# A change to a kernel

A Trainium2 kernel in Tile. Each change is traced through the code before it is run; then its result is given, and at the end why.

## The inputs

From the reference program:

~~~python
D_MODEL = 1024
BATCH = 1
SEQ = 1024
DEPTH = 2
GRID_W = 64
CTX_LEN = 256
EPS = 1e-6
ROPE_THETA = 10000.0
F32 = jnp.float32
A_HEADS = 4
A_QK_DIM = 64
A_V_DIM = 2 * A_QK_DIM
A_WIDTH = A_HEADS * A_V_DIM
A_PROJ = 2 * (A_HEADS * 2 * A_QK_DIM) + A_WIDTH
Q_BLOCK = 128
B_HEADS = 8
B_HEAD = 64
B_WIDTH = B_HEADS * B_HEAD
B_DECAY_LORA = 64
B_AAA_LORA = 64
B_GATE_LORA = 128
B_GN_EPS = 64e-5
B_PROJ = 3 * B_WIDTH + B_DECAY_LORA + B_AAA_LORA + B_GATE_LORA
C_HEADS = 8
C_HEAD = 64
C_WIDTH = C_HEADS * C_HEAD
C_GROUPS = 2
C_REP = C_HEADS // C_GROUPS
C_STATE = 128
C_CONV = 5
C_CHUNK = 128
C_CONV_DIM = C_WIDTH + 2 * C_GROUPS * C_STATE
C_PROJ = C_WIDTH + C_CONV_DIM + 2 * C_HEADS
D_HEADS = 4
D_KEY = 64
D_VAL = 128
D_WIDTH = D_HEADS * D_VAL
D_GATE_LORA = 16
D_GATE_TAU = 16.0
D_CHUNK = 64
D_PROJ = 2 * D_HEADS * D_KEY + 2 * D_WIDTH + D_GATE_LORA
MLP_HIDDEN = 4 * D_MODEL
EVEN_IN = A_PROJ + B_PROJ
ODD_IN = C_PROJ + D_PROJ
MIX_WIDTH = A_WIDTH + B_WIDTH
~~~

The reference program's inputs, by name, type and shape:

~~~text
x: float32 [1, 1024, 1024]
c: float32 [1, 1024]
ctx: float32 [1, 256, 1024]
c_ctx: float32 [1024]
l0_mod_w: float32 [1024, 6144]
l0_mod_b: float32 [6144]
l0_norm1: float32 [1024]
l0_norm2: float32 [1024]
l0_w_in: float32 [1024, 3328]
l0_w_out: float32 [1024, 1024]
l0_mlp_w1: float32 [1024, 4096]
l0_mlp_w2: float32 [4096, 1024]
l0_lam_q1: float32 [64]
l0_lam_k1: float32 [64]
l0_lam_q2: float32 [64]
l0_lam_k2: float32 [64]
l0_subln: float32 [128]
l0_mu: float32 [1792]
l0_w0_f: float32 [512]
l0_w2_f: float32 [64, 512]
l0_w0_b: float32 [512]
l0_w2_b: float32 [64, 512]
l0_a0: float32 [512]
l0_a2: float32 [64, 512]
l0_g2: float32 [128, 512]
l0_k_k: float32 [512]
l0_k_a: float32 [512]
l0_r_k: float32 [512]
l0_lnx_w: float32 [512]
l0_lnx_b: float32 [512]
l1_mod_w: float32 [1024, 6144]
l1_mod_b: float32 [6144]
l1_norm1: float32 [1024]
l1_norm2: float32 [1024]
l1_w_in: float32 [1024, 3104]
l1_w_out: float32 [1024, 1024]
l1_mlp_w1: float32 [1024, 4096]
l1_mlp_w2: float32 [4096, 1024]
l1_conv_w: float32 [5, 1024]
l1_conv_b: float32 [1024]
l1_dt_bias_f: float32 [8]
l1_a_log_f: float32 [8]
l1_dt_bias_b: float32 [8]
l1_a_log_b: float32 [8]
l1_d_skip: float32 [8]
l1_ssm_norm: float32 [512]
l1_gk_up_f: float32 [16, 256]
l1_gk_b_f: float32 [256]
l1_gk_up_b: float32 [16, 256]
l1_gk_b_b: float32 [256]
l1_gla_norm: float32 [128]
final_norm: float32 [1024]
~~~

## The kernel

This version passes the check below. Parts that the changes do not touch are left out, as marked.

~~~python
import math
from contextlib import ExitStack, contextmanager
from itertools import chain, count
import numpy as np
import concourse.bass as bass
import concourse.tile as tile
from concourse import mybir
F32 = mybir.dt.float32
F32R = mybir.dt.float32r
I32 = mybir.dt.int32
AF = mybir.ActivationFunctionType
ALU = mybir.AluOpType
AX = mybir.AxisListType
P = 128
NCTX = 256
NLAT = 1024
NT = NCTX + NLAT
ALL_GROUPS = ((0, 256), (256, 512), (768, 512))
# ... lines 19 to 23 left out
class Net:
    def __init__(self, es, tc, ins):
        self.es, self.tc, self.nc, self.ins = es, tc, tc.nc, ins
        pool = lambda name, bufs=1, **k: es.enter_context(tc.tile_pool(name=name, bufs=bufs, **k))
        self.const = pool("const")
        self.frame(NCTX, NT)
        self.dram = pool("dram", 1, space=DRAM)
        self.nq, self.ps = 0, None
# ... lines 32 to 36 left out
    def last(self, engine):
        return next(i for i in reversed(self.nc.cur_bb.bb.instructions) if i.engine == engine)
    @contextmanager
    def pools(self, **kw):
        with ExitStack() as es:
            for k, b in kw.items():
                setattr(self, k, es.enter_context(self.tc.tile_pool(name=k, bufs=b)))
            yield
    def banks(self, turn, **kw):
        if self.ps:
            self.ps.__exit__(None, None, None)
        self.ps = self.tc.tile_pool(name="ps", bufs=1, space=PSUM)
        self.bank = self.ps.__enter__()
        self.nb, self.turn = kw, turn
# ... lines 51 to 53 left out
        raw = self.wp.tile([P, w], F32, name="wraw", tag="wraw", bufs=self.nw[0])
# ... lines 55 to 59 left out
    def psum(self, n=512, tag=None):
        if tag is None:
            tag = self.turn[self.nq % len(self.turn)]
            self.nq += 1
        return self.bank.tile([P, n], F32, name=tag, tag=tag, bufs=self.nb[tag])
# ... lines 65 to 70 left out
    def split(self, hi, lo, src, eng_hi="v", eng_lo="g"):
        nc = self.nc
        if eng_hi == "a":
            nc.scalar.copy(out=hi, in_=src)
        else:
            nc.vector.tensor_copy(out=hi, in_=src)
        e = nc.gpsimd if eng_lo == "g" else nc.vector
        e.tensor_tensor(out=lo, in0=src, in1=hi.bitcast(F32), op=ALU.subtract)
# ... lines 79 to 92 left out
        for _ in range(iters):
# ... lines 94 to 99 left out
        self.ident = c.tile([P, P], F32, name="ident")
# ... lines 101 to 103 left out
        self.ones = c.tile([P, 1], F32, name="ones")
# ... lines 105 to 109 left out
    def cond(self, c2):
        nc = self.nc
        s = self.const.tile([P, 8, 32], F32, name="silu_c")
        raw = self.const.tile([P, 8, 2], F32, name="c_raw")
# ... lines 114 to 119 left out
        self.silu_c = s
    def mod(self, pool, bufs, modw, modb, which, out):
        nc = self.nc
        for ch in range(4):
            acc = self.psum(256, self.mod_tag)
            for half in range(2):
                for q in range(4):
                    if q % 2 == 0:
                        raw = pool.tile([P, 2, 256], F32, name="mraw", tag="mraw", bufs=bufs)
# ... lines 129 to 131 left out
            row = pool.tile([P, 256], F32, name="modrow", tag="modrow", bufs=1)
# ... lines 133 to 140 left out
    def mods(self, pool, bufs, modw, modb, which, names):
        outs = [self.const.tile([P, 8, 2], F32, name=nm) for nm in names]
        def steps():
            for w, o in zip(which, outs):
                yield from self.mod(pool, bufs, modw, modb, w, o)
        return outs, steps()
    def silu_rows(self, pool, tag):
        nc = self.nc
        rows = pool.tile([P, 2, 1024], F32, name="silu_r")
        for j in range(2):
            for half in range(2):
                ps = self.psum(512, tag)
                for q in range(4):
                    kt = half * 4 + q
                    nc.tensor.matmul(ps[:, q * P : q * P + P], self.silu_c[:, kt, j : j + 1].to_broadcast([P, P]), self.ident,
                                     start=True, stop=True)
                nc.scalar.copy(out=rows[:, j, half * 512 : half * 512 + 512], in_=ps)
        return rows
    def mods_dot(self, pool, rows, bufs, modt, modb, which, names, ctx):
        nc = self.nc
        outs = [self.const.tile([P, 8, 2], F32, name=nm) for nm in names]
        def steps():
            for (t0, w), o, both in zip(which, outs, ctx):
                if not both:
                    nc.gpsimd.memset(o[:, :, 1:2], 0.0)
                for t in range(8):
                    raw = pool.tile([P, 1024], F32, name="mdw", tag="mdw", bufs=bufs)
                    nc.sync.dma_start(out=raw, in_=modt[t0 + t])
                    with self.tc.issue_after(self.last(mybir.EngineType.DVE)):
                        for j in range(1 + both):
                            junk = pool.tile([P, 1024], F32, name="mdj", tag="mdj", bufs=1)
                            nc.vector.tensor_tensor_reduce(out=junk, in0=raw, in1=rows[:, j], scale=1.0, scalar=modb[:, 8 * w + t : 8 * w + t + 1],
# ... lines 173 to 178 stand in the diff
        self.nc.vector.scalar_tensor_tensor(out=out, in0=scale, scalar=1.0, in1=g.unsqueeze(2).to_broadcast([P, 8, 2]),
                                            op0=ALU.add, op1=ALU.mult)
        return out
    def rms_rows(self, pool, xs, g0, gn, eps=1e-6):
        nc = self.nc
        s = slice(g0, g0 + gn)
        nb = gn // P
        tile = lambda nm, bufs: pool.tile([P, 512], F32, name=nm, tag=nm, bufs=bufs)[:, :gn]
        parts = []
        for i, x in enumerate(xs):
            if i < 2:
                sq = tile(f"sq{i}", 1)
                parts.append(sq)
            else:
                sq = tile("lnsq", self.nsq) if self.nsq else tile("adat", self.nadat)
# ... lines 194 to 202 left out
        rs = self.rsqrt_small(pool, ssq, nb, 1.0 / 1024, eps, f"n{nb}")
# ... lines 204 to 244 left out
        for g0, gn in groups:
# ... lines 246 to 255 left out
        for g0, gn in groups:
# ... lines 257 to 260 left out
    def mlp(self, pool, xs, h, w1, w2, gate, groups, aside=iter(()), after=None, wide=None):
        nc = self.nc
        NH = 32
        wide = wide or groups
        hid = {}
        def tile(j):
            w = self.wload(w1[j])
            hh = pool.tile([P, self.nt], F32R, name="hidh", tag="hidh", bufs=3)
            hl = pool.tile([P, self.nt], F32R, name="hidl", tag="hidl", bufs=3)
            def evict(ps, g0, gn):
                r = pool.tile([P, 512], F32, name="relu", tag="relu", bufs=1)[:, :gn]
                nc.scalar.activation(out=r, in_=ps, func=AF.Relu)
                nc.gpsimd.tensor_tensor(out=r, in0=r, in1=r, op=ALU.mult)
                self.split(hh[:, g0 : g0 + gn], hl[:, g0 : g0 + gn], r, eng_lo="v")
            hid[j] = (hh, hl)
            return w, evict
# ... lines 277 to 307 left out
class Rwkv:
# ... lines 309 to 312 left out
        self.kr = [d.tile([10, P, 2, 4, P], F32, name=f"rw_kr{i}") for i in range(2)]
# ... lines 314 to 316 left out
        self.bv = d.tile([4, P, NT], F32, name="rw_bv")
# ... lines 318 to 344 left out
    def pair(self, pool, i, r, kf, v, lora, w2f, w2b, a2, g2):
# ... lines 346 to 351 left out
        for g0, gn in ALL_GROUPS:
# ... lines 353 to 356 left out
        kk = pool.tile([P, NT], F32, name="rw_kk", tag="rw_kk", bufs=1)
        nc.scalar.activation(out=kk, in_=kf, func=AF.Copy, scale=one("k_k"))
        sq = tmp("rw_sq")
        nc.scalar.activation(out=sq, in_=kk, func=AF.Square)
        ss = n.psum(20)
# ... lines 362 to 366 left out
        for g0, gn in ALL_GROUPS:
# ... lines 368 to 380 left out
        bv = tmp("rw_bv")
        for g0, gn in ALL_GROUPS:
# ... lines 383 to 387 left out
        for g0, gn in ALL_GROUPS:
# ... lines 389 to 392 left out
        for d in range(2):
# ... lines 394 to 399 left out
            for b0 in (0, 4, 8):
                nb = min(4, 10 - b0)
# ... lines 402 to 408 left out
        for d, (w2, hw0) in enumerate(((w2f, "hw0f"), (w2b, "hw0b"))):
# ... lines 410 to 423 left out
            E = pool.tile([P, 20, 65], F32, name="rw_E", tag="rw_E", bufs=1)
# ... lines 425 to 429 left out
            for src, e, eng, to in ((kk, E[:, :, 0:64], nc.vector, 0), (kka, Ei, nc.gpsimd, (0, 1)),
# ... lines 431 to 435 left out
                if eng is nc.vector:
                    nc.sync.dma_start(out=self.kr[d][:, :, to, i].rearrange("w p t -> p w t"), in_=t.rearrange("p (w t) -> p w t", t=P))
                    continue
                for rows, slot in zip((slice(0, 64), slice(64, P)), to):
# ... lines 440 to 444 left out
    def natural(d, sw):
        return sw if d == 0 else (1 - sw if sw < 2 else 11 - sw)
    def front(self, sw, o):
# ... lines 448 to 455 stand in the diff
        sc, bt = {}, {}
        o.update(kr=kr, sc=sc, bt=bt)
        for c in range(2):
            for d in range(2):
                tok = slice(c * 64, c * 64 + 64)
                ps = [n.psum(512, "rw") for _ in range(2)]
                for i in range(4):
                    for hh in range(2):
                        rows = slice(64 * hh, 64 * hh + 64)
                        nc.tensor.matmul(ps[hh][:, i * P : i * P + P], bk[d][rows, i, c], kr[d][rows, :, i, tok], start=True, stop=True)
# ... lines 466 to 472 stand in the diff
                    sc[d, c].append(s)
                yield
# ... lines 475 to 481 stand in the diff
        sav = [[T([P, 2, 256], f"sav{hh}", 4) for hh in range(2)] for c in range(2)]
        for c in range(2):
            for hh, rows in enumerate((slice(64, P), slice(0, 64))):
                for d in range(2):
# ... lines 486 to 497 stand in the diff
                sa, sb = o["sc"][d, c]
                for i in range(4):
                    cc = slice(i * 64, i * 64 + 64)
# ... lines 501 to 513 stand in the diff
        for j in range(NB):
            nc.vector.stream_shuffle(out=mr[:, :, j:NB, j], in_=mc[:, :, j:NB], mask=[b + j for b in range(0, 32, NB) for _ in range(NB)])
            if j % 2:
                yield
        uc = T([P, NU, NB], "iuc")
        nc.gpsimd.tensor_copy(out=uc, in_=k["eye8"].unsqueeze(1).to_broadcast([P, NU, NB]))
        pr = T([P, NU, NB], "ipr")
        for t in range(1, NB):
            nc.vector.tensor_tensor(out=pr[:, :, 0 : t + 1], in0=uc[:, :, 0 : t + 1], in1=mr[:, :, t, 0 : t + 1], op=ALU.mult)
# ... lines 523 to 529 stand in the diff
    def inverse(self, o):
        n, nc, k, pool = self.n, self.nc, self.k, self.pool
        NU = 16
        T = lambda shape, nm, bufs=2: pool.tile(shape, F32, name=nm, tag=nm, bufs=bufs)
        of = lambda q: o["sc"][q // 8, q // 4 % 2]
        v = o["v"]
        units = lambda ps: ps.rearrange("p (i t) -> p i t", i=NU)
# ... lines 537 to 543 stand in the diff
                for hh, b, r in quads:
                    nc.tensor.matmul(ps[r, q * 32 : q * 32 + 32], of(q)[hh][r, q % 4, 32 * b : 32 * b + 32], tt[r, q], start=True, stop=True)
            nc.scalar.activation(out=wt, in_=units(ps), func=AF.Copy, scale=-1.0)
            yield
            ps = n.psum(512, "rw")
            for q in range(NU):
                for hh, b, r in quads:
                    nc.tensor.matmul(ps[r, q * 32 : q * 32 + 32], wt[r, q], v[r, q], start=True, stop=True)
            mask = odd(k[f"o{half}"].bitcast(I32).unsqueeze(1)).to_broadcast([P, NU, 16 // half, half])
            nc.vector.copy_predicated(out=odd(v), data=odd(units(ps)), mask=mask)
# ... lines 554 to 560 stand in the diff
            nc.gpsimd.tensor_copy(out=u[r, :, 32:64], in_=v[r])
        ps = n.psum(512, "rw")
# ... lines 563 to 580 stand in the diff
                nc.vector.tensor_copy(out=u[up[hh], :, 32:64], in_=src)
            else:
                nc.scalar.copy(out=u[up[hh], :, 32:64], in_=src)
        o["u"] = u
    def step(self, sw, c, o):
# ... lines 586 to 665 stand in the diff
        ps = n.psum(512, tag)
        nc.tensor.matmul(ps, k["headmean"], flat(yc), start=True, stop=True)
        nc.vector.tensor_tensor(out=flat(yc), in0=flat(yc), in1=ps, op=ALU.subtract)
        nc.scalar.activation(out=t, in_=yc, func=AF.Square)
        yield
        yield
        ss = n.psum(8, tag)
        for i in range(4):
            nc.tensor.matmul(ss[:, 2 * i : 2 * i + 2], t[:, i], k["head2"], start=True, stop=True)
        inv = n.rsqrt_small(pool, ss, 8, 1.0 / 64, 64e-5, f"gn{d}")
# ... lines 676 to 678 left out
        ps = n.psum(512, tag)
        for i in range(4):
            for hh in range(2):
                nc.tensor.matmul(ps[64 * hh : 64 * hh + 64, i * P : i * P + P], inv[:, 2 * i + hh : 2 * i + hh + 1].to_broadcast([P, 64]),
                                 n.ident, start=True, stop=True)
        nc.vector.tensor_tensor(out=flat(yc), in0=flat(yc), in1=ps, op=ALU.mult)
        for i in range(4):
# ... lines 686 to 692 stand in the diff
    def loaded(self, pool, src):
        t = pool.tile([P, 4, P], F32, name="po_l", tag="po_l", bufs=PL)
# ... lines 695 to 701 stand in the diff
        d = net.dram
        mk = lambda nm: [[d.tile([P, NT], F32, name=f"at_{nm}{h}{s}") for s in "hl"] for h in range(4)]
        self.q, self.kk = mk("q"), mk("k")
        self.v = [d.tile([P, 10, P], F32, name=f"at_v{h}") for h in range(4)]
        self.o = d.tile([4, 2, P, NT], F32, name="at_o")
    def project(self, pool, h, W, rope, i):
        self.qk(pool, W(i), h, self.q[i], 0.125, rope)
        self.qk(pool, W(4 + i), h, self.kk[i], 1.0, rope)
# ... lines 710 to 724 left out
    def store(self, pool, t, dst, g0, gn):
        n, nc = self.n, self.nc
        hi = pool.tile([P, 512], F32R, name="at_hi", tag="at_hi", bufs=2)[:, :gn]
        lo = pool.tile([P, 512], F32R, name="at_lo", tag="at_lo", bufs=1)[:, :gn]
# ... lines 729 to 743 left out
    def lam(self, pool, lamv):
# ... lines 745 to 748 left out
        ps = n.psum(2)
        for m in range(2):
            nc.tensor.matmul(ps[:, m : m + 1], pr[:, m : m + 1].to_broadcast([P, P]), n.ones, start=True, stop=True)
        e = pool.tile([P, 2], F32, name="lam_e")
        nc.scalar.activation(out=e, in_=ps, func=AF.Exp)
        nl = pool.tile([P, 1], F32, name="lam_n")
# ... lines 755 to 868 stand in the diff
        rs = n.rsqrt_small(self.pool, ms, 10, 1.0 / 128, 1e-5, "at")
# ... lines 870 to 886 stand in the diff
        self.n, self.nc, self.k = net, net.nc, k
        d = net.dram
# ... lines 889 to 891 left out
        self.bt = d.tile([10, P, 256], F32, name="ss_bt")
        self.cf = d.tile([8, P, 2, P], F32, name="ss_cf")
        self.z = d.tile([4, P, NLAT], F32, name="ss_z")
        self.seen = set()
# ... lines 896 to 916 left out
    def by_token(self, pool, f, dst):
        n, nc = self.n, self.nc
        for b0 in range(0, 10, 4):
            nb = min(4, 10 - b0)
# ... lines 921 to 952 left out
        ps = n.psum(320, "sp")
# ... lines 954 to 957 left out
        nc.scalar.copy(out=self.dt, in_=ps.rearrange("p (w c) -> p w c", c=32)[:, :, 0:16])
# ... lines 959 to 961 left out
        ps = n.psum(480, "sp")
        for s, nm in enumerate(("upto", "from", "all")):
# ... lines 964 to 966 left out
        nc.scalar.copy(out=tot, in_=psv[:, 2])
# ... lines 968 to 975 left out
    def scan(self, pool, ypool):
        n, nc = self.n, self.nc
        self.pool = pool
        T = self.tile
# ... lines 980 to 1011 left out
    def tile(self, shape, nm, bufs=1):
        return self.pool.tile(shape, F32, name=nm, tag=nm, bufs=bufs)
    def intra(self, w):
        n, nc, k, T = self.n, self.nc, self.k, self.tile
# ... lines 1016 to 1040 left out
                nc.tensor.matmul(pd, k["after" if d == 0 else "before"], rl.rearrange("p h t -> p (h t)"), start=d == 0, stop=d == 1)
# ... lines 1042 to 1046 left out
        py = n.psum(512, "mm")
        for hd in range(8):
# ... lines 1049 to 1061 left out
        n, nc, k, T = self.n, self.nc, self.k, self.tile
# ... lines 1063 to 1065 left out
        pe, py = n.psum(512, "sp"), n.psum(512, "mm")
# ... lines 1067 to 1077 left out
    def post(self, w, o):
        n, nc, k, T = self.n, self.nc, self.k, self.tile
        t0 = w * P
        x, z, y = T([P, 4, P], f"su0{w % 2}"), T([P, 4, P], f"su1{w % 2}"), self.y[w]
        nc.sync.dma_start(out=x, in_=self.xf[w])
        nc.sync.dma_start(out=z, in_=self.z[:, :, t0 : t0 + P].rearrange("j p t -> p j t"))
        for j in range(4):
            nc.vector.scalar_tensor_tensor(out=y[:, j], in0=x[:, j], scalar=k["d_skip"][:, j : j + 1], in1=y[:, j], op0=ALU.mult, op1=ALU.add)
        nc.gpsimd.tensor_tensor(out=y, in0=y, in1=z, op=ALU.mult)
        nc.scalar.activation(out=x, in_=y, func=AF.Square)
        ss = n.psum(2, "si")
        for j in range(4):
            nc.tensor.matmul(ss[:, j // 2 : j // 2 + 1], x[:, j], n.ones, start=j % 2 == 0, stop=j % 2 == 1)
        rs = n.rsqrt_small(self.pool, ss, 2, 1.0 / 256, 1e-6, "ss")
        bc = n.psum(256, "si")
        for g in range(2):
            nc.tensor.matmul(bc[:, g * P : g * P + P], rs[:, g : g + 1].to_broadcast([P, P]), n.ident, start=True, stop=True)
        for j in range(4):
            nc.vector.scalar_tensor_tensor(out=y[:, j], in0=y[:, j], scalar=k["ssm_norm"][:, j : j + 1], in1=bc[:, j // 2 * P : j // 2 * P + P],
                                           op0=ALU.mult, op1=ALU.mult)
        n.split(o[0][:, :, t0 : t0 + P], o[1][:, :, t0 : t0 + P], y, "a")
LEVELS = (32, 16, 8, 4, 2, 1)
class Gla:
# ... lines 1101 to 1119 left out
    def values(self, pool, w, h, j):
        n, nc = self.n, self.nc
        def evict(ps, g0, gn):
            t = pool.tile([P, 512], F32, name="zg", tag="zg", bufs=3)[:, :gn]
            nc.scalar.copy(out=t, in_=ps)
            vt = pool.tile([P, 4, P], F32, name="gf_vt", tag="gf_vt", bufs=2)[:, : gn // P]
            ps = n.psum(gn, "ss")
            for b in range(gn // P):
                nc.tensor.transpose(ps[:, b * P : b * P + P], t[:, b * P : b * P + P], n.ident)
            nc.scalar.copy(out=vt, in_=ps.rearrange("p (w f) -> p w f", f=P))
            nc.sync.dma_start(out=self.vt[g0 : g0 + gn, j, :].rearrange("(w p) f -> p w f", p=P), in_=vt)
        n.proj(w, h, ALL_GROUPS, evict)
# ... lines 1132 to 1140 left out
        self.L = {}
# ... lines 1142 to 1234 left out
    def scan(self, pool, keep):
        n, nc = self.n, self.nc
        T = lambda shape, nm, bufs=1: pool.tile(shape, F32, name=nm, tag=nm, bufs=bufs)
# ... lines 1238 to 1244 left out
        R = (slice(0, 64), slice(64, 128))
# ... lines 1246 to 1284 left out
    def post(self, pool, o):
        n, nc, k = self.n, self.nc, self.k
        for h in range(4):
            for s in (slice(0, 512), slice(512, 1024)):
                g = pool.tile([P, 512], F32, name="gp_g", tag="gp_g", bufs=2)
                sq = pool.tile([P, 512], F32, name="gp_sq", tag="gp_sq", bufs=1)
                nc.sync.dma_start(out=g, in_=self.g[h][:, s])
                y = self.y[h][:, s]
                nc.scalar.activation(out=sq, in_=y, func=AF.Square)
                ss = n.psum(4, "si")
                for b in range(4):
                    nc.tensor.matmul(ss[:, b : b + 1], sq[:, b * P : b * P + P], n.ones, start=True, stop=True)
                rs = n.rsqrt_small(pool, ss, 4, 1.0 / 128, 1e-6, "gl")
                bc = n.psum(512, "si")
                for b in range(4):
                    nc.tensor.matmul(bc[:, b * P : b * P + P], rs[:, b : b + 1].to_broadcast([P, P]), n.ident, start=True, stop=True)
                nc.vector.scalar_tensor_tensor(out=y, in0=y, scalar=k["gla_norm"], in1=bc, op0=ALU.mult, op1=ALU.mult)
                nc.vector.tensor_tensor(out=y, in0=y, in1=g, op=ALU.mult)
                n.split(o[h][0][:, s], o[h][1][:, s], y, "a")
                yield
# ... lines 1305 to 1316 left out
NB=8
# ... lines 1318 to 1361 left out
def pack_inputs(inp):
# ... lines 1363 to 1406 left out
    ms = masks(), masks1()
    for l, m in enumerate(ms):
        A[f"cols{l}"], off[f"cols{l}"] = pack(cols[l])
# ... lines 1410 to 1419 stand in the diff
        nc = n.nc
        dma = nc.sync.dma_start
        n.consts(I["ident"], I["sel"])
        k0, k1 = {}, {}
        def packed(pool, k, nm):
            t = pool.tile([P, I[nm].shape[1]], F32, name="t_" + nm)
            dma(out=t, in_=I[nm])
            k.update({s: t[:, a:b] for s, (a, b) in off[nm].items()})
        packed(n.const, k0, "cols0")
        packed(n.const, k1, "cols1")
        n.cond(I["c2"])
        x1 = n.dram.tile([8, P, NLAT], F32, name="x1")
        L = lambda name: tc.tile_pool(name=name, bufs=1)
        R = lambda name: tc.tile_pool(name=name, bufs=1, side="right")
# ... lines 1434 to 1442 left out
        def finish(steps):
            for _ in steps:
                pass
        def mix_steps(xs, w, k0, o, gate, groups, ms=range(8), tags=None):
# ... lines 1447 to 1468 left out
        nc.vector.tensor_scalar(out=k0["subln8"], in0=k0["subln"], scalar1=1.0 - (0.8 - 0.6 * math.exp(0.0)), scalar2=None, op0=ALU.mult)
        rw, at = Rwkv(n, k0), Attn(n, k0)
        mods0 = lambda pool, bufs, which, *names: n.mods(pool, bufs, I["modw0"], k0["mod_b"], which, names)
        with n.pools(wp=1, act=16):
# ... lines 1473 to 1483 left out
            with R("prep") as pp:
                lo = pp.tile([P, 1536], F32, name="lora")
# ... lines 1486 to 1488 left out
                dma(out=rope, in_=I["rope"].rearrange("p (a t) -> p a t", a=2))
                lw = lo[0:64, 0:512], lo[0:64, 512:1024], lo[:, 0:512], lo[:, 1024:1536]
                wdad = rw.shifted(pp, W(24), h, 12, "f_lo")
                gd = rw.shifted(pp, W(25), h, 13, "f_v")
                lr = rw.lora(pp, wdad, gd)
                for i in range(4):
                    kf = rw.shifted(pp, W(16 + i), h, 4 + i, "f_k")
                    r = rw.shifted(pp, W(12 + i), h, i, "f_r")
                    v = rw.shifted(pp, W(20 + i), h, 8 + i, "f_v")
# ... lines 1498 to 1517 stand in the diff
        n.nw = (2, 3)
        n.nadat, n.nsq, n.pool_adds = 2, NSQ, True
        xres = ExitStack()
        xp = xres.enter_context(R("xp"))
        npool = xres.enter_context(R("np"))
        with R("o") as op:
            def loaded(src, i, cuts=(0, NT)):
                t = op.tile([P, 2, NT], F32R, name="o", tag="o", bufs=4)
                for a, b in zip(cuts, cuts[1:]):
                    dma(out=t[:, :, a:b].bitcast(F32), in_=src[i][:, :, a:b].rearrange("s p t -> p s t"))
                return t[:, 0], t[:, 1]
            os = [loaded(rw.o, i, CUTS) for i in range(4)]
# ... lines 1530 to 1532 left out
            os = [loaded(at.o, i) for i in range(4)]
# ... lines 1534 to 1553 left out
        for g0, gn in LAT_GROUPS:
# ... lines 1555 to 1583 left out
        with R("glt") as pp, L("feat") as fp:
            aside = chain(gl.scores(pp, ap), gl.decayed(pp, keep), gl.scan(gls, keep))
# ... lines 1586 to 1655 left out
    I = {k: nc.dram_tensor(f"in_{k}_dram", v.shape, _mybir.dt.float32, kind="ExternalInput").ap() for k, v in arrays.items()}
# ... lines 1657 to 1662 left out
~~~

## The check

Each version is built for the chip and then run in the instruction-level simulator with its race detector on. The run must end, and the outputs must be finite and agree with the reference within bounds. A version can fail by a data race, a semaphore race, a deadlock, NaN or inf, wrong values, a read of memory that it has not written, or a refusal by the build. The simulator fills memory that was never written with NaN and refuses most reads of bytes that still belong to an earlier tile. Tile gives a tile its slot at its first write; tiles of one tag take their slots in the order in which the code first writes them, while other ready work may be reordered; a deadlock over slots is found when the kernel is built. The race detector takes semaphore waits and drains, with what follows from them, as order. Queue order serves between TensorE's matmuls and transposes, except in the row-tile case below; on another engine it does not order a compute instruction's write after an earlier compute instruction's read, whatever the distance. It also counts as data races, when nothing orders them, two engines on one PSUM bank and 32-partition quadrant, reads included; two matmuls from different row tiles of one tiling mode into one bank and quadrant; and two Pool instructions in which different Q7 cores both read or both write the same 16 partitions, the cores being counted from each operand's start partition. A wait on an engine's compute instruction covers its earlier compute instructions. Most reads of SBUF or PSUM bytes last written under another tensor's name are refused, padding included.

## Change 1, to the kernel above

~~~diff
--- before.py
+++ after.py
@@ -173,6 +173,29 @@
                                                            op0=ALU.mult, op1=ALU.add, accum_out=o[:, t, j : j + 1])
                     if t % 2:
                         yield
+        return outs, steps()
+    def mods_mul(self, pool, tag, bufs, modt, modb, which, names):
+        nc, E = self.nc, mybir.EngineType
+        outs = [self.const.tile([P, 8, 2], F32, name=nm) for nm in names]
+        def steps():
+            for j in range(2):
+                row = pool.tile([P, 1024], F32, name="silu_r", tag="silu_r", bufs=1)
+                for half in range(2):
+                    ps = self.psum(512, tag)
+                    for q in range(4):
+                        nc.tensor.matmul(ps[:, q * P : q * P + P], self.silu_c[:, half * 4 + q, j : j + 1].to_broadcast([P, P]), self.ident,
+                                         start=True, stop=True)
+                    nc.scalar.copy(out=row[:, half * 512 : half * 512 + 512], in_=ps)
+                for (t0, w), o in zip(which, outs):
+                    for t in range(8):
+                        raw = pool.tile([P, 1024], F32, name="mdw", tag="mdw", bufs=bufs)
+                        nc.sync.dma_start(out=raw, in_=modt[t0 + t])
+                        with self.tc.issue_after(self.last(E.Pool)), self.tc.issue_after(self.last(E.Activation)):
+                            nc.gpsimd.tensor_tensor(out=raw, in0=raw, in1=row, op=ALU.mult)
+                            nc.scalar.activation(out=raw, in_=raw, func=AF.Copy, accum_out=o[:, t, j : j + 1])
+                        yield
+            for (t0, w), o in zip(which, outs):
+                nc.gpsimd.tensor_tensor(out=o, in0=o, in1=modb[:, 8 * w : 8 * w + 8].unsqueeze(2).to_broadcast([P, 8, 2]), op=ALU.add)
         return outs, steps()
     def mod_gain(self, g, scale, name):
         out = self.const.tile([P, 8, 2], F32, name=name)
@@ -448,8 +471,8 @@
         n, nc, k, pool = self.n, self.nc, self.k, self.pool
         T = lambda shape, nm, bufs=1: pool.tile(shape, F32, name=nm, tag=nm, bufs=bufs)
         bk = [T([P, 4, 2, P], "rbk", 3) for d in range(2)]
-        mb = T([P, 2, 2, 4, 64], "imb", 2)
-        kr = [T([P, 2, 4, P], "rkr", 6) for d in range(2)]
+        mb = T([P, 2, 2, 4, 64], "imb", 1)
+        kr = [T([P, 2, 4, P], "rkr", 4) for d in range(2)]
         for d in range(2):
             nc.sync.dma_start(out=kr[d], in_=self.kr[d][sw])
             nc.sync.dma_start(out=bk[d], in_=self.bk[d][:, :, 2 * sw : 2 * sw + 2].rearrange("p i c s t -> p i c (s t)"))
@@ -466,7 +489,7 @@
                 sc[d, c] = []
                 for hh in range(2):
                     rows = slice(64 * hh, 64 * hh + 64)
-                    s = T([P, 4, P], f"rs{hh}", 10)
+                    s = T([P, 4, P], f"rs{hh}", 6)
                     nc.vector.tensor_tensor(out=s, in0=ps[hh].rearrange("p (i t) -> p i t", i=4),
                                             in1=k["scmask"].unsqueeze(1).to_broadcast([P, 4, P]), op=ALU.mult)
                     nc.gpsimd.tensor_tensor(out=mb[rows, d, c], in0=s[rows, :, 0:64], in1=k["d8"][rows].unsqueeze(1).to_broadcast([64, 4, 64]), op=ALU.mult)
@@ -475,7 +498,7 @@
                 ps = n.psum(512, "rw")
                 for i in range(4):
                     nc.tensor.transpose(ps[:, i * P : i * P + P], bk[d][:, i, c], n.ident)
-                bt[d, c] = T([P, 4, P], "rbt", 10)
+                bt[d, c] = T([P, 4, P], "rbt", 6)
                 nc.scalar.copy(out=bt[d, c], in_=ps.rearrange("p (i f) -> p i f", i=4))
                 yield
         yield from self.blocks(mb.rearrange("p d c i t -> p (d c i) t"), o)
@@ -486,12 +509,9 @@
                     src = self.vt[d][sw * P + c * 64 : sw * P + c * 64 + 64, hh].rearrange("t i f -> t (i f)")
                     nc.sync.dma_start(out=sav[c][hh][rows, d], in_=src)
         o["sav"] = sav
-    def back(self, o):
-        yield from self.values(o)
-        yield from self.inverse(o)
     def values(self, o):
         n, nc = self.n, self.nc
-        o["bv"] = self.pool.tile([P, 2, 512], F32, name="rbv", tag="rbv", bufs=2)
+        o["bv"] = []
         for c in range(2):
             ps = n.psum(512, "rw")
             for d in range(2):
@@ -501,13 +521,14 @@
                     oc = slice(d * 256 + i * 64, d * 256 + i * 64 + 64)
                     nc.tensor.matmul(ps[0:64, oc], sa[64:128, i, 0:64], o["sav"][c][0][64:128, d, cc], start=True, stop=True)
                     nc.tensor.matmul(ps[64:128, oc], sb[0:64, i, 0:64], o["sav"][c][1][0:64, d, cc], start=True, stop=True)
-            nc.scalar.copy(out=o["bv"][:, c], in_=ps)
+            o["bv"].append(self.pool.tile([P, 512], F32, name="rbv", tag="rbv", bufs=3))
+            nc.scalar.copy(out=o["bv"][c], in_=ps)
             yield
     def blocks(self, mb, o):
         n, nc, k, pool = self.n, self.nc, self.k, self.pool
         NU = 16
         T = lambda shape, nm, bufs=2: pool.tile(shape, F32, name=nm, tag=nm, bufs=bufs)
-        mc = T([P, NU, NB], "imc")
+        mc = T([P, NU, NB], "imc", 1)
         nc.vector.tensor_reduce(out=mc, in_=mb.rearrange("p u (b t) -> p u t b", t=NB), op=ALU.add, axis=AX.X)
         nc.gpsimd.tensor_tensor(out=mc, in0=mc, in1=k["neg8"].unsqueeze(1).to_broadcast([P, NU, NB]), op=ALU.add)
         mr = T([P, NU, NB, NB], "imr", 1)
@@ -523,7 +544,7 @@
             nc.vector.tensor_reduce(out=uc[:, :, t], in_=pr[:, :, 0 : t + 1], op=ALU.add, axis=AX.X, negate=True)
             yield
         nb = 32 // NB
-        v = T([P, NU, 32], "id", 2)
+        v = T([P, NU, 32], "id", 1)
         nc.gpsimd.tensor_tensor(out=v.rearrange("p u (b t) -> p u b t", t=NB), in0=uc.unsqueeze(2).to_broadcast([P, NU, nb, NB]),
                                 in1=k["blk8"].rearrange("p (b t) -> p b t", t=NB).unsqueeze(1).to_broadcast([P, NU, nb, NB]), op=ALU.mult)
         o["v"] = v
@@ -537,7 +558,7 @@
         quads = [(hh, b, slice(64 * hh + 32 * b, 64 * hh + 32 * b + 32)) for b in range(2) for hh in range(2)]
         for half in (8, 16)[NB // 16 :]:
             odd = lambda t: t.rearrange("p u (b h t) -> p u b h t", h=2, t=half)[:, :, :, 1]
-            tt, wt = T([P, NU, 32], "itt"), T([P, NU, 32], "iwt")
+            tt, wt = T([P, NU, 32], "itt", 1), T([P, NU, 32], "iwt", 1)
             nc.vector.transpose(out=tt, in_=v)
             ps = n.psum(512, "rw")
             for q in range(NU):
@@ -554,7 +575,7 @@
             yield
         up, dn = [slice(0, 32), slice(64, 96)], [slice(32, 64), slice(96, 128)]
         u = T([P, NU, 64], "iu", 2)
-        tt, wt = T([P, NU, 32], "itt"), T([P, NU, 32], "iwt")
+        tt, wt = T([P, NU, 32], "itt", 1), T([P, NU, 32], "iwt", 1)
         nc.vector.transpose(out=tt, in_=v)
         nc.gpsimd.tensor_scalar(out=u[:, :, 0:32], in0=v, scalar1=k["top"][:, 0:1], scalar2=1.0, op0=ALU.mult, op1=ALU.mult)
         for r in dn:
@@ -563,18 +584,17 @@
         for q in range(NU):
             for hh in range(2):
                 nc.tensor.matmul(ps[dn[hh], q * 32 : q * 32 + 32], of(q)[hh][up[hh], q % 4, 32:64], tt[up[hh], q], start=True, stop=True)
-        yield
         for hh in range(2):
             src = units(ps[dn[hh]])
             if hh:
                 nc.vector.tensor_scalar(out=wt[dn[hh]], in0=src, scalar1=-1.0, scalar2=None, op0=ALU.mult)
             else:
                 nc.scalar.activation(out=wt[dn[hh]], in_=src, func=AF.Copy, scale=-1.0)
+        yield
         ps = n.psum(512, "rw")
         for q in range(NU):
             for hh in range(2):
                 nc.tensor.matmul(ps[up[hh], q * 32 : q * 32 + 32], wt[dn[hh], q], v[dn[hh], q], start=True, stop=True)
-        yield
         for hh in range(2):
             src = units(ps[up[hh]])
             if hh:
@@ -586,80 +606,91 @@
         n, nc, pool = self.n, self.nc, self.pool
         A, B = slice(0, 64), slice(64, 128)
         last = sw == 9 and c == 1
-        tag = "ry" if sw == 9 else "rw"
         tok = slice(c * 64, c * 64 + 64)
         units = [(d, i, hh, rows) for d in range(2) for i in range(4) for hh, rows in enumerate((A, B))]
         part = lambda t, d, i: t[:, (4 * d + i) * 64 : (4 * d + i) * 64 + 64]
         kr, sav, S = o["kr"], o["sav"][c], self.S
-        ps = n.psum(512, tag)
+        ps = n.psum(512, "rw")
         for d, i, hh, rows in units:
             nc.tensor.matmul(part(ps, d, i)[rows], kr[d][rows, 0, i, tok], S[rows, d, i], start=True, stop=True)
+        pm = pool.tile([P, 512], F32, name="rpm", tag="rpm", bufs=2)
+        nc.vector.tensor_tensor(out=pm, in0=o["bv"][c], in1=ps, op=ALU.add)
         yield
-        pm = pool.tile([P, 512], F32, name="rpm", tag="rpm", bufs=2)
-        nc.vector.tensor_tensor(out=pm, in0=o["bv"][:, c], in1=ps, op=ALU.add)
-        ps = n.psum(512, tag)
+        ps = n.psum(512, "rw")
         for d, i, hh, rows in units:
             nc.tensor.matmul(part(ps, d, i)[rows], o["u"][rows, 8 * d + 4 * c + i], part(pm, d, i)[rows], start=True, stop=True)
-        yield
         flat = lambda t: t.rearrange("p d f -> p (d f)")
         nc.scalar.activation(out=flat(sav[0][A]), in_=ps[A], func=AF.Copy, scale=-1.0)
         nc.vector.tensor_scalar(out=flat(sav[1][B]), in0=ps[B], scalar1=-1.0, scalar2=None, op0=ALU.mult)
+        yield
         cc = lambda i: slice(i * 64, i * 64 + 64)
         if not last:
-            ps = n.psum(512, tag)
+            ps = n.psum(512, "rw")
             for d, i, hh, rows in units:
                 nc.tensor.matmul(part(ps, d, i)[rows], o["bt"][d, c][:, i, 64 * hh : 64 * hh + 64], sav[hh][:, d, cc(i)], start=True, stop=True)
-            yield
             Sn = pool.tile([P, 2, 4, 64], F32, name="S", tag="S", bufs=2)
             s8 = lambda t: t.rearrange("p d i t -> p (d i) t")
             nc.vector.tensor_tensor(out=s8(Sn), in0=s8(S), in1=ps.rearrange("p (u t) -> p u t", u=8), op=ALU.add)
             nc.vector.tensor_tensor(out=s8(Sn), in0=s8(Sn), in1=self.end[:, 2 * sw + c, :].unsqueeze(2).to_broadcast([P, 8, 64]), op=ALU.mult)
             self.S = Sn
-        ps = n.psum(512, tag)
+        yield
+        ps = n.psum(512, "rw")
         for q, (d, i, hh, rows) in enumerate(units):
             nc.tensor.matmul(part(ps, d, i)[rows], S[rows, d, i], kr[d][rows, 1, i, tok], start=q < 2, stop=False)
         for q, (d, i, hh, rows) in enumerate(units):
             nc.tensor.matmul(part(ps, d, i)[rows], sav[hh][:, d, cc(i)], o["sc"][d, c][hh][:, i, 64:P], start=False, stop=q >= 14)
         if c == 0:
             o["y"] = self.out.tile([P, 2, 4, P], F32, name="ryt", tag="ryt", bufs=2)
-        yield
         nc.scalar.copy(out=o["y"][:, :, :, tok].rearrange("p d i t -> p (d i) t"), in_=ps.rearrange("p (u t) -> p u t", u=8))
-        yield
         if c == 1:
             for d in range(2):
                 w, y = self.natural(d, sw), o["y"][:, d]
                 if w in self.half:
-                    self.posts.append(self.post(self.out, w, d, y, "rz" if sw < 9 else "mm"))
+                    self.posts.append(self.post(self.out, w, d, y, "mm"))
                 else:
                     self.half.add(w)
                     nc.sync.dma_start(out=self.yd[w], in_=y)
+        yield
     def window(self, sw, o):
         for c in range(2):
             yield from self.step(sw, c, o)
-    def scan(self, pool, aside):
+    def prep(self, sw, o):
+        yield from self.front(sw, o)
+        yield from self.values(o)
+        yield from self.inverse(o)
+    def output(self):
+        while True:
+            if self.posts:
+                yield from self.posts.pop(0)
+            yield
+    def scan(self, pool, asides):
         self.pool = pool
         self.half, self.posts = set(), []
-        os = [{} for _ in range(12)]
-        for g in (self.front(0, os[0]), self.back(os[0]), self.front(1, os[1])):
-            for _ in g:
-                pass
+        os = [{} for _ in range(11)]
+        for _ in self.prep(0, os[0]):
+            pass
         self.start(pool)
+        output, q = self.output(), 0
         for sw in range(10):
-            turn = [self.window(sw, os[sw])] + [self.back(os[sw + 1])] * (sw < 9) + [self.front(sw + 2, os[sw + 2])] * (sw < 8) + self.posts
-            self.posts = []
-            for q in count():
+            turn = [self.window(sw, os[sw])] + [self.prep(sw + 1, os[sw + 1])] * (sw < 9)
+            while turn:
                 turn = [g for g in turn if next(g, 0) is None]
-                if not turn:
-                    break
-                if q % 8 == 4:
-                    next(aside, None)
+                next(output)
+                q += 1
+                for every, steps in asides:
+                    if q % every == 0:
+                        next(steps, None)
+            os[sw].clear()
+        while self.posts:
+            next(output)
+        next(output)
     def post(self, pool, w, d, y, tag):
         n, nc, k = self.n, self.nc, self.k
         s = slice(w * P, w * P + P)
         load = lambda src: self.loaded(pool, src)
         flat = lambda t: t.rearrange("p i t -> p (i t)")
         t, bv, g = load(self.yd[w]), load(self.bv[:, :, s].rearrange("i p t -> p i t")), load(self.g[:, :, s].rearrange("i p t -> p i t"))
-        yc = pool.tile([P, 4, P], F32, name="po_y", tag="po_y", bufs=PY)
+        yc = pool.tile([P, 4, P], F32, name="po_y", tag="po_y", bufs=1)
         way = lambda x, back: x[:, :, ::-1] if back else x
         nc.gpsimd.tensor_tensor(out=yc, in0=way(y, d == 1), in1=way(t, d == 0), op=ALU.add)
         yield
@@ -686,7 +717,7 @@
             nc.scalar.activation(out=yc[:, i], in_=yc[:, i], func=AF.Identity, scale=k["lnx_w"][:, i : i + 1], bias=k["lnx_b"][:, i : i + 1])
         nc.gpsimd.tensor_tensor(out=yc, in0=yc, in1=bv, op=ALU.add)
         nc.gpsimd.tensor_tensor(out=yc, in0=yc, in1=g, op=ALU.mult)
-        hi, lo = (pool.tile([P, 4, P], F32R, name=nm, tag=nm, bufs=2) for nm in ("po_hi", "po_lo"))
+        hi, lo = (pool.tile([P, 4, P], F32R, name=nm, tag=nm, bufs=1) for nm in ("po_hi", "po_lo"))
         n.split(hi, lo, yc)
         for part, t in enumerate((hi, lo)):
             nc.sync.dma_start(out=self.o[:, part, :, s].rearrange("i p t -> p i t"), in_=t.bitcast(F32))
@@ -695,7 +726,6 @@
         self.nc.sync.dma_start(out=t, in_=src)
         return t
 SWAP16 = list(range(16, 32)) + list(range(16))
-E_BUFS = 4
 class Attn:
     def __init__(self, net, k):
         self.n, self.nc, self.k = net, net.nc, k
@@ -755,114 +785,107 @@
         nc.vector.tensor_tensor(out=nl, in0=e[:, 1:2], in1=e[:, 0:1], op=ALU.subtract)
         nc.vector.tensor_scalar(out=nl, in0=nl, scalar1=-(0.8 - 0.6 * math.exp(0.0)), scalar2=None, op0=ALU.add)
         self.nlam = nl
-    def heads(self, pool, others):
+    def heads(self, pool):
         self.pool = pool
         ahead, norm = iter(()), iter(())
         for hd in range(4):
-            for qp in range(5):
-                if qp == 0:
-                    kv = self.load(hd)
-                o = self.queries(hd, qp)
-                for b in range(2):
-                    for m in range(2):
-                        self.scores(o, kv[0], b, m)
-                        yield
-                        for _ in range(2 if b + m else 0):
-                            if next(ahead, 0) is None:
-                                yield
-                        next(norm, None)
-                        others = [g for g in others if next(g, 0) is None]
-                    self.differ(o, b)
+            yield from ahead
+            ahead = iter(())
+            K, v = self.load(hd)
+            for qb in range(10):
+                o = self.queries(hd, qb)
+                for m in range(2):
+                    self.scores(o, K, m)
+                    yield
+                    next(ahead, None)
+                    next(ahead, None)
+                    next(norm, None)
+                self.differ(o, qb)
                 yield from ahead
-                ahead = self.mix(hd, qp, kv[1], o)
-                if qp == 0:
+                ahead = self.mix(qb, v, o)
+                if qb == 1:
                     yield from norm
                     if hd:
-                        norm = self.norm(hd - 1, *self.whole)
+                        norm = self.norm(hd - 1, *whole)
+            whole = self.oT, self.rz
         yield from ahead
-        yield from self.norm(3, *self.whole)
+        yield from self.norm(3, *whole)
     def tile(self, nm, dt=F32R, w=NT, bufs=1):
         return self.pool.tile([P, w], dt, name=nm, tag=nm, bufs=bufs)
     def load(self, hd):
         n, nc, tl = self.n, self.nc, self.tile
         K = []
         for m in range(2):
-            k = tl(f"ak{m}", bufs=2)
+            k = tl(f"ak{m}")
             for half in range(2):
                 nc.sync.dma_start(out=k[64 * half : 64 * half + 64].bitcast(F32), in_=self.kk[hd][half][64 * m : 64 * m + 64])
             K.append(k)
-        v = tl("av", F32, bufs=2).rearrange("p (w f) -> p w f", f=P)
+        v = tl("av", F32).rearrange("p (w f) -> p w f", f=P)
         nc.sync.dma_start(out=v, in_=self.v[hd])
         self.rz = self.pool.tile([P, 10], F32, name="a_rz", tag="a_rz", bufs=2)
+        self.oT = tl("a_o", F32, bufs=2)
         return K, v
-    def queries(self, hd, qp):
+    def queries(self, hd, qb):
         nc, tl = self.nc, self.tile
-        tiny = lambda nm: self.pool.tile([P, 2, 2], F32, name=nm, tag=nm, bufs=2)
-        QS = []
+        tiny = lambda nm: self.pool.tile([P, 2], F32, name=nm, tag=nm, bufs=2)
+        QS, s = [], slice(qb * P, qb * P + P)
         for m in range(2):
-            qh, ql = tl(f"aqh{m}", F32R, 256, 2), tl(f"aql{m}", F32R, 256, 2)
-            for half in range(2):
-                nc.sync.dma_start(out=qh[64 * half : 64 * half + 64].bitcast(F32),
-                                  in_=self.q[hd][0][64 * m : 64 * m + 64, qp * 256 : qp * 256 + 256])
-                nc.sync.dma_start(out=ql[64 * half : 64 * half + 64].bitcast(F32),
-                                  in_=self.q[hd][1][64 * m : 64 * m + 64, qp * 256 : qp * 256 + 256])
-            QS.append((qh, ql))
-        return dict(q=QS, nk=256 if qp == 0 else NT, mx=tiny("a_mx"), z=tiny("a_z"), r=tiny("a_r"), e={}, rz=self.rz, part=slice(2 * qp, 2 * qp + 2))
-    def scores(self, o, K, b, m):
+            qs = [tl(f"aq{m}{x}", F32R, P, 2) for x in "hl"]
+            for part, t in enumerate(qs):
+                for half in range(2):
+                    nc.sync.dma_start(out=t[64 * half : 64 * half + 64].bitcast(F32), in_=self.q[hd][part][64 * m : 64 * m + 64, s])
+            QS.append(qs)
+        return dict(q=QS, nk=256 if qb < 2 else NT, mx=tiny("a_mx"), z=tiny("a_z"), r=tiny("a_r"), e={}, rz=self.rz, oT=self.oT)
+    def scores(self, o, K, m):
         n, nc = self.n, self.nc
-        q, nk = slice(b * P, b * P + P), o["nk"]
-        e = o["e"][b, m] = self.tile(f"a_e{m}", F32, bufs=E_BUFS)
-        ps = n.psum(1536, f"at{m}")
+        nk = o["nk"]
+        e = o["e"][m] = self.tile(f"a_e{m}", F32, bufs=3 - 2 * m)
+        ps = n.psum(1536, "at")
         qh, ql = o["q"][m]
         for k0 in range(0, nk, 512):
             s = slice(k0, min(k0 + 512, nk))
-            nc.tensor.matmul(ps[:, s], qh[:, q], K[m][:, s], start=True, stop=False)
-            nc.tensor.matmul(ps[:, s], ql[:, q], K[m][:, s], start=False, stop=True)
-        mx = o["mx"][:, b, m : m + 1]
+            nc.tensor.matmul(ps[:, s], qh, K[m][:, s], start=True, stop=False)
+            nc.tensor.matmul(ps[:, s], ql, K[m][:, s], start=False, stop=True)
+        mx = o["mx"][:, m : m + 1]
         nc.vector.tensor_reduce(out=mx, in_=ps[:, :nk], op=ALU.max, axis=AX.X, negate=True)
-        nc.scalar.activation(out=e[:, :nk], in_=ps[:, :nk], func=AF.Exp, bias=mx, accum_out=o["z"][:, b, m : m + 1])
-    def differ(self, o, b):
+        nc.scalar.activation(out=e[:, :nk], in_=ps[:, :nk], func=AF.Exp, bias=mx, accum_out=o["z"][:, m : m + 1])
+    def differ(self, o, qb):
         nc = self.nc
-        z, r, nk = o["z"][:, b], o["r"][:, b], o["nk"]
+        z, r, nk = o["z"], o["r"], o["nk"]
         nc.vector.reciprocal(out=r, in_=z)
-        nc.gpsimd.tensor_copy(out=o["rz"][:, o["part"].start + b : o["part"].start + b + 1], in_=r[:, 0:1])
+        nc.gpsimd.tensor_copy(out=o["rz"][:, qb : qb + 1], in_=r[:, 0:1])
         f = self.pool.tile([P, 1], F32, name="a_f", tag="a_f", bufs=4)
         nc.vector.scalar_tensor_tensor(out=f, in0=r[:, 1:2], scalar=self.nlam, in1=z[:, 0:1], op0=ALU.mult, op1=ALU.mult)
-        e0, e1 = o["e"][b, 0][:, :nk], o["e"][b, 1][:, :nk]
+        e0, e1 = o["e"][0][:, :nk], o["e"][1][:, :nk]
         nc.vector.scalar_tensor_tensor(out=e0, in0=e1, scalar=f, in1=e0, op0=ALU.mult, op1=ALU.add)
-    def mix(self, hd, qp, v, o):
+    def mix(self, qb, v, o):
         n, nc, tl = self.n, self.nc, self.tile
-        es, nb = o["e"], o["nk"] // 256
-        if qp == 0:
-            self.oT = tl("a_o", F32, bufs=2)
-        oT, rz = self.oT, o["rz"]
-        po = n.psum(256, "po")
+        e, nb, oT = o["e"][0], o["nk"] // P, o["oT"]
+        po = n.psum(512, "po")[:, :P]
         ws = []
-        for k2 in range(nb + 1):
-            if k2 < nb:
+        for k0 in range(0, nb + 4, 4):
+            if k0 < nb:
+                w = min(4, nb - k0)
                 ps = n.psum(512, "mm")
-                for kk in range(2):
-                    c = slice(k2 * 256 + kk * P, k2 * 256 + kk * P + P)
-                    for b in range(2):
-                        nc.tensor.transpose(ps[:, kk * 256 + b * P : kk * 256 + b * P + P], es[b, 0][:, c], n.ident)
-                ws.append(tl("a_w", F32, 512, 3))
-                nc.scalar.copy(out=ws[k2], in_=ps)
-            for kk in range(2 if k2 else 0):
-                kb = 2 * k2 - 2 + kk
-                nc.tensor.matmul(po, v[:, kb], ws[k2 - 1][:, kk * 256 : kk * 256 + 256], start=kb == 0, stop=kb == 2 * nb - 1)
-            yield
-        nc.scalar.copy(out=oT[:, qp * 256 : qp * 256 + 256], in_=po)
-        if qp == 4:
-            self.whole = oT, rz
+                for kk in range(w):
+                    nc.tensor.transpose(ps[:, kk * P : kk * P + P], e[:, (k0 + kk) * P : (k0 + kk) * P + P], n.ident)
+                ws.append(tl("a_w", F32, 512, 2))
+                nc.scalar.copy(out=ws[-1][:, : w * P], in_=ps[:, : w * P])
+            if k0:
+                for kb in range(k0 - 4, min(k0, nb)):
+                    nc.tensor.matmul(po, v[:, kb], ws[k0 // 4 - 1][:, kb % 4 * P : kb % 4 * P + P], start=kb == 0, stop=kb == nb - 1)
+            if k0 < nb:
+                yield
+        nc.scalar.copy(out=oT[:, qb * P : qb * P + P], in_=po)
     def norm(self, hd, oT, rz):
         n, nc, tl = self.n, self.nc, self.tile
-        sq = tl("a_oh", F32)
-        nc.scalar.activation(out=sq, in_=oT, func=AF.Square)
-        yield
-        yield
-        ss = n.psum(10, "mm")
-        for b in range(10):
-            nc.tensor.matmul(ss[:, b : b + 1], sq[:, b * P : b * P + P], n.ones, start=True, stop=True)
+        ss = n.psum(512, "mm")[:, :10]
+        for g0, gn in ALL_GROUPS:
+            sq = tl("a_oh", F32, 512, 2)
+            nc.scalar.activation(out=sq[:, :gn], in_=oT[:, g0 : g0 + gn], func=AF.Square)
+            for b in range(gn // P):
+                c = g0 // P + b
+                nc.tensor.matmul(ss[:, c : c + 1], sq[:, b * P : b * P + P], n.ones, start=True, stop=True)
         ms = self.pool.tile([P, 10], F32, name="a_ms", tag="a_ms", bufs=1)
         nc.vector.tensor_tensor(out=ms, in0=rz, in1=rz, op=ALU.mult)
         nc.vector.tensor_tensor(out=ms, in0=ms, in1=ss, op=ALU.mult)
@@ -870,17 +893,16 @@
         nc.vector.tensor_tensor(out=rs, in0=rs, in1=rz, op=ALU.mult)
         for g0, gn in ALL_GROUPS:
             yield
-            yield
-            ps = n.psum(gn, "mm")
+            ps = n.psum(512, "mm")
             for b in range(gn // P):
                 c = g0 // P + b
                 nc.tensor.matmul(ps[:, b * P : b * P + P], rs[:, c : c + 1].to_broadcast([P, P]), n.ident, start=True, stop=True)
             s = slice(g0, g0 + gn)
-            nc.vector.scalar_tensor_tensor(out=oT[:, s], in0=oT[:, s], scalar=self.k["subln8"], in1=ps, op0=ALU.mult, op1=ALU.mult)
-        oh, ol = tl("a_oh"), tl("a_ol")
-        n.split(oh, ol, oT)
-        nc.sync.dma_start(out=self.o[hd, 0], in_=oh.bitcast(F32))
-        nc.sync.dma_start(out=self.o[hd, 1], in_=ol.bitcast(F32))
+            nc.vector.scalar_tensor_tensor(out=oT[:, s], in0=oT[:, s], scalar=self.k["subln8"], in1=ps[:, :gn], op0=ALU.mult, op1=ALU.mult)
+            oh, ol = tl("a_oh", F32R, 512, 2)[:, :gn], tl("a_ol", F32R, 512)[:, :gn]
+            n.split(oh, ol, oT[:, s])
+            nc.sync.dma_start(out=self.o[hd, 0][:, s], in_=oh.bitcast(F32))
+            nc.sync.dma_start(out=self.o[hd, 1][:, s], in_=ol.bitcast(F32))
 CH = P
 class Ssd:
     def __init__(self, net, k):
@@ -1410,10 +1432,9 @@
         A[f"masks{l}"], off[f"masks{l}"] = pack(m)
     return {k: np.ascontiguousarray(v, dtype=F) for k, v in A.items()}, off
 CUTS = (0, 256, 384, 1152, 1280)
-PL = 6
+PL = 3
 NSQ = 1
 MRAW = 12
-PY = 2
 def network(tc, I, off, out):
     with ExitStack() as es:
         n = Net(es, tc, I)
@@ -1498,20 +1519,14 @@
                     rw.pair(pp, i, r, kf, v, lr, *lw)
                     at.project(pp, h, W, rope, i)
             at.lam(n.const, k0["lamv"])
-        heads = L("at")
-        n.banks(("rw",), rw=5, rz=2, ry=1)
-        post = L("post")
-        rw.out = post.__enter__()
-        with R("scan") as sp, n.pools(mo=1):
-            (g1, sh2, sc2, g2), mods = n.mods_dot(n.mo, n.silu_rows(n.mo, "rz"), 2, I["modt0"], k0["mod_b"],
-                                                  [(8 * q, 2 + q) for q in range(4)], ("g1", "sh2", "sc2", "g2"), (True,) * 4)
-            rw.scan(sp, mods)
+        n.banks(("rw",), at=1, mm=1, po=1, rw=3)
+        with L("at") as ap, L("post") as rw.out, R("scan") as sp, n.pools(mo=1):
+            (g1, sh2, sc2, g2), mods = n.mods_mul(n.mo, "mm", 2, I["modt0"], k0["mod_b"], [(8 * q, 2 + q) for q in range(4)], ("g1", "sh2", "sc2", "g2"))
+            heads = at.heads(ap)
+            rw.scan(sp, ((3, heads), (4, mods)))
+            finish(heads)
             finish(mods)
             gain2 = n.mod_gain(k0["norm2"], sc2, "gain2")
-        n.banks(("mm",), at0=1, at1=1, mm=1, po=1)
-        finish(at.heads(heads.__enter__(), rw.posts))
-        heads.__exit__(None, None, None)
-        post.__exit__(None, None, None)
         m0.__exit__(None, None, None)
         usual()
         n.wp = es.enter_context(R("wp"))
~~~

### Trace

1. The diff, in order.
 - `mods_mul` is new: a Pool multiply in place, then a ScalarE sum with `accum_out`; tags `silu_r`, `mdw`; PSUM tag `mm`.
 - `front`: `imb` 2 to 1, `rkr` 6 to 4, `rs{hh}` 10 to 6, `rbt` 10 to 6.
 - `values`: one `[P, 2, 512]` tile becomes two `[P, 512]` tiles, bufs 3.
 - `blocks`/`inverse`: `imc`, `id`, `itt`, `iwt` to 1; yields move.
 - `step`: always tag `rw`, four segments. Posts use `mm`.
 - `scan`: one `prep` per window, new `output()` drives posts, asides at every 3 and 4 trips.
 - `post`: `po_y`, `po_hi`, `po_lo` to 1, `PL` 3; `PY`, `E_BUFS` go.
 - `Attn`: 128-query blocks; `a_e0` 3, `a_e1` 1, `at`, `po`, `mm` one slot each.
 - `network`: banks at=1, mm=1, po=1, rw=3; `heads` and `mods` are asides of the scan.

2. PSUM space. `at` is 1536 fp32 = 6144 B = 3 banks; mm 1, po 1, rw 3. The sum is 8 banks, exactly what a partition has by the Trainium skill's page on PSUM. It fits.

3. SBUF space, in bytes per partition, for the phase.
 - Before: scan 12288+8192+24576+40960+20480+16384+8192+1024+4096+2048+4096+8192+8192+4096+4096 = 166912; post 32768; mo 20480. Sum 220160.
 - After: scan 12288+4096+16384+24576+12288+16384+6144+512+4096+2048+2048+4096+8192+4096+4096 = 121344; post 20480; mo 12288; at 15360+10240+20480+4096+4096+4096+2048 = 60416. Sum 214528.
 - Tiles of a few dozen bytes (`a_rz`, `a_mx`, `a_ms`) do not use up the 5632 B gained. Both sums lie above the 212992 B that the skill gives as usable, but the first belongs to a build that passes, so the builder's bound lies higher, and the new peak is below the old one.

4. Can `mods_mul` read or compute something illegal? `row` is written in both halves of 512 before the first multiply. `tensor_tensor` on Pool touches only SBUF. The accumulator writes column `[:, t, j]` for t 0..7, j 0..1, so all 16 columns are written before the closing add of `modb[:, 8 * w : 8 * w + 8]`. `finish(mods)` precedes `mod_gain`. The edges of `issue_after` point back to instructions already traced. Nothing fails here.

5. Could the smaller scan rings deadlock? Trips of window sw: step 0 takes trips 0 to 3, step 1 takes 4 to 7; prep writes scores at trips 0, 2, 4, 6 and `bt` at 1, 3, 5, 7.
 - `rs0` has 6 slots: four held plus new ones at trips 0 and 2. The third, at trip 4, takes the slot of (d 0, c 0), last read in step 0's fourth segment, trip 3. The fourth, at trip 6, takes (1, 0), also free.
 - `rbt`: the third, at trip 5, needs the tile last read at trip 2.
 - `rkr`: 2 + 2 = 4. `rbk`: two per prep, read only in its own front. `iu`: one held, one built. `sav{hh}`: 2 + 2. `rbv`: `values` comes after the window's eight segments.
 - `imb`, `imc`, `id`, `itt`, `iwt` live within one prep, and no two preps overlap.
 Each slot's last accessor precedes the new first write in code. No cycle appears.

6. Can the single `mm` slot be held across a yield? `mix` copies `ps` to `a_w` before its yield; `post` and `norm` consume theirs in the same segment where the lines are printed; `mods_mul` copies at once. Lines 676 to 678 are not printed. `po` is held through one `mix`, and the next starts only after `yield from ahead`. It closes for the printed lines.

7. Attention indices. For nb = 2: k0 = 0 transposes two blocks, k0 = 4 multiplies kb 0, 1 with stop at 1. For nb = 10: k0 = 0, 4, 8, 12 multiply kb none, 0–3, 4–7, 8–9. `ws[2]` takes the slot of `ws[0]`, last read at k0 = 4. A partial `a_w` is read only over its two written blocks. `whole` is set before the qb 1 of hd 1. `norm` needs four advances and gets two per qb from qb 2 on, so `a_o` of hd-1 is free in time for hd+1. Correct.

8. Is every post driven to its end? Posts enter at `c == 1`. `natural(1, sw)` is 11 - sw from sw 2, so sw 1 and sw 6 to 9 append two each. For sw 6 to 8 the prep leaves well over ten trips after trip 7, and whatever is left is carried in `output`.
 Last window: `turn` holds only the window. Trip 7 appends P1 (w 9, d 0) and P2 (w 2, d 1). With no backlog, `next(output)` pops P1 and runs its first segment; trip 8 empties `turn` and advances P1 once more.

9. The drain follows: `while self.posts: next(output)`. Inside, `yield from self.posts.pop(0)` removes a post from the list before running it. P1 finishes, then P2 is popped and runs to its first yield, just after `yc` is added. The list is now empty and the loop ends. The single `next(output)` left resumes P2 through `headmean`, the subtraction and `Square`, then stops at the next yield. A backlog would only delay this; the final pop still gets one segment plus one.

10. What remains of P2? Its two further yields are printed before `ss`, and `nc.sync.dma_start(out=self.o[:, part, :, s]...)` stands after them. `output` is local to `scan`, and the old hand-over `at.heads(heads.__enter__(), rw.posts)` is removed. `finish(heads)` and `finish(mods)` do not reach it. P2's stores of hi and lo are therefore never issued, for w = 2, tokens 256 to 384.

11. Who reads those bytes? `os = [loaded(rw.o, i, CUTS) for i in range(4)]` with `CUTS = (0, 256, 384, 1152, 1280)` has a piece exactly 256:384, for both parts. No other printed line writes that slice. Only `post` for w = 2 would, and w = 2's first visit at sw 2 went to `self.yd`. The load reads DRAM that holds only the simulator's NaN fill, and it feeds the output mix.

12. Weighing: rings, banks and space close by counting. The unfinished last post is certain on every schedule. It should first be met as a load of never-written DRAM; if the run were let on, NaN would follow into the residual. The forecast is a read of unwritten memory, with NaN as the nearest alternative.

Verdict before the run: it reads memory that it has not written, or goes out of bounds (chance of passing: 3 in 100).

### Result

The version produced NaN or inf.

~~~text
NonfiniteError: rw_o_109 has 32768 nan elements, 100%
~~~

## Trying a fix

Steps 9 to 11 found it. `rw_o_109` is `self.o`; the 32768 elements, 100% NaN, are one load's 256:384 piece, 2 × 128 × 128. `output` must keep a post listed until its stores are issued, so that `while self.posts` covers it.

~~~diff
--- before.py
+++ after.py
@@ -662,5 +662,6 @@
         while True:
             if self.posts:
-                yield from self.posts.pop(0)
+                yield from self.posts[0]
+                self.posts.pop(0)
             yield
     def scan(self, pool, asides):
~~~

The running post now stays at the head of `self.posts`, and later ones are appended behind it, so the drain runs w 9 and then w 2 to their stores before `scan` returns. The trips before the drain keep their order, and no tile or slot is added. Each of the ten posts runs once, and the closing `next(output)` finds an empty list. The remaining risk is a race or a wrong value that the NaN stop hid. Chance of passing: 84 in 100.

The patched version passed the check.

The pass confirms that every listed post reaches its stores before `scan` returns, and that no later fault stood behind this one in the check; the patched version was not run on a chip. The patch cures the fault. It gives up no overlap and no part of the change: segments run in the same order up to the drain. The closing `next(output)` now runs no segment of a post.

## Why change 1 failed

The rule that decides the case comes from the code and the check: a generator's remaining segments run only when it is advanced, so a store left in them is never built, and the simulator fills memory that was never written with NaN.

The previous kernel was safe because `self.posts` went into `at.heads`, whose last `others` had ample turns. A chip would be harmed too: no instruction stores that slice, so stale DRAM bytes enter the output mix. No run on a chip shows this.

The trace in hindsight. The cause was reached, the kind of failure was not. Steps 9 to 11 decided it.

Step 12 is right about where the fault is met: the reported count fits that load. It is false in "The forecast is a read of unwritten memory": the report is NaN, which the step named only as the nearest alternative.

Step 10 is false in "Its two further yields": two yields follow `Square` and the post is suspended at the first, so one is left before `ss`.

The sums 166912, 220160, 121344 and 214528 recount correctly. Step 6 rested partly on left-out lines. The patched version keeps the rings, banks and `mods_mul`, which settles those doubts for the checker.

To carry over. When a generator pops work from a list and then runs it, an empty list does not mean the work is finished. In a change that moves such a driver, keep the item listed until it is done, run the item's generator to its end, or count the yields of the last item up to its final store.
